# A change to a kernel

A Trainium2 kernel in raw Bass. Each change is traced through the code before it is run; then its result is given, and at the end why.

## The inputs

From the reference program:

~~~python
D_MODEL = 1024
BATCH = 1
SEQ = 1024
DEPTH = 2
N_EVEN = (DEPTH + 1) // 2
N_ODD = DEPTH // 2
HEAD_DIM = 64
ATTN_HEADS = D_MODEL // (2 * HEAD_DIM)
ATTN_KV_HEADS = max(1, ATTN_HEADS // 4)
WINDOW = 128
ATTN_BLOCK = 128
SSM_D_INNER = D_MODEL // 2
SSM_HEAD_DIM = 64
SSM_HEADS = SSM_D_INNER // SSM_HEAD_DIM
SSM_GROUPS = 2
SSM_D_STATE = 128
SSM_CONV = 4
SSM_CHUNK = 128
SSM_CONV_CH = SSM_D_INNER + 2 * SSM_GROUPS * SSM_D_STATE
Q_COLS = ATTN_HEADS * HEAD_DIM
KV_COLS = ATTN_KV_HEADS * HEAD_DIM
MIX_WIDTH = Q_COLS + SSM_D_INNER
IN_COLS = Q_COLS + 2 * KV_COLS + SSM_D_INNER + SSM_CONV_CH + SSM_HEADS
CONV_CH = D_MODEL
CONV_KERNEL = 31
MOE_GROUPS = 4
MOE_EXPERTS_PER_GROUP = 8
MOE_EXPERTS = MOE_GROUPS * MOE_EXPERTS_PER_GROUP
MOE_TOP_K = 2
EXPERT_FF = D_MODEL // 2
MOE_BLOCK = 128
RMS_EPS = 1e-6
LN_EPS = 1e-5
kernel_name = 'hybrid_swa_ssd_conformer_hmoe'
~~~

The reference program's inputs, by name, type and shape:

~~~text
x: float32 [1, 1024, 1024]
mix_norm_g: float32 [1, 1024]
w_in: float32 [1, 1024, 2312]
q_norm_g: float32 [1, 64]
k_norm_g: float32 [1, 64]
attn_sinks: float32 [1, 8]
ssm_conv_w: float32 [1, 4, 1024]
ssm_conv_b: float32 [1, 1024]
ssm_dt_bias: float32 [1, 8]
ssm_a_log: float32 [1, 8]
ssm_d: float32 [1, 8]
ssm_out_norm_g: float32 [1, 512]
w_out: float32 [1, 1024, 1024]
conv_norm_g: float32 [1, 1024]
conv_w_pw1: float32 [1, 1024, 2048]
conv_b_pw1: float32 [1, 2048]
conv_w_dw: float32 [1, 31, 1024]
conv_b_dw: float32 [1, 1024]
conv_ln_g: float32 [1, 1024]
conv_ln_b: float32 [1, 1024]
conv_w_pw2: float32 [1, 1024, 1024]
conv_b_pw2: float32 [1, 1024]
moe_norm_g: float32 [2, 1024]
moe_w_group: float32 [2, 1024, 4]
moe_b_group: float32 [2, 4]
moe_w_expert: float32 [2, 1024, 32]
moe_b_expert: float32 [2, 4, 8]
moe_w_gate_up: float32 [2, 32, 1024, 1024]
moe_w_down: float32 [2, 32, 512, 1024]
~~~

## The kernel

This version passes the check below. Parts that the changes do not touch are left out, as marked.

~~~python
from contextlib import ExitStack
import math
import numpy as np
import concourse.bass as bass
import concourse.mybir as mybir
from concourse.alu_op_type import AluOpType as ALU
F32 = mybir.dt.float32
I32 = mybir.dt.int32
BF16 = mybir.dt.bfloat16
ACT = mybir.ActivationFunctionType
AX = mybir.AxisListType
P = 128
D = 1024
T = 1024
NT = T // P
KD = D // P
DH = 64
# ... lines 18 to 20 left out
DI = 512
CONV_CH = 1024
SCONV = 4
KC = CONV_CH // P
Q0, K0, DT0, Z0, X0 = 0, 512, 768, 776, 1288
# ... lines 26 to 28 left out
CT = D // P
# ... lines 30 to 38 left out
TB = 32
# ... lines 40 to 53 left out
class Link:
    def __init__(self, eng, sem, per=None):
        self.eng, self.sem, self.per, self.base, self.n = eng, sem, per, 0, 0
    def begin(self, turn):
        if self.per is not None and self.n:
            assert self.n == self.per, (self.n, self.per)
        self.base, self.n = turn * self.per, 0
    def __call__(self, ins):
# ... lines 62 to 67 stand in the diff
    if not (isinstance(value, int) and value <= 0):
        eng.wait_ge(sem, value)
def semaphores(nc, ctx, suffix=""):
    made = []
    def clear():
        numbers = sorted(s.num for s in made)
        with nc.Block() as block:
            @block.gpsimd
            def _(pool):
                first = 0
                for n in range(1, len(numbers) + 1):
                    if n == len(numbers) or numbers[n] != numbers[n - 1] + 1:
                        pool.sem_clear(range(numbers[first], numbers[n - 1] + 1))
                        first = n
# ... lines 82 to 86 left out
class Trunk:
    def __init__(self, nc, ins, out):
        self.nc, self.i, self.out = nc, ins, out
    def build(self):
        nc = self.nc
        with ExitStack() as ctx:
            self.ctx = ctx
            sb = lambda name, shape, dt=F32: ctx.enter_context(nc.sbuf_tensor(name, shape, dt))
            self.x = sb("x_res", [P, NT, D])
            self.ident = sb("ident", [P, P])
            self.upper = sb("upper", [P, P])
            self.ones = sb("ones", [P, P])
            self.mhalf = sb("mhalf", [P, 16])
            self.ps = ctx.enter_context(nc.psum_tensor("ps", [P, 8, 512], F32))
# ... lines 101 to 106 stand in the diff
            self.dma_sems = [{n: ctx.enter_context(nc.semaphore(f"{n}_{layer}")) for n in (
                "table_made", "gathered0", "gathered1", "gathered2", "stored0", "stored1", "stored2", "stored3", "stored4", "stored5",
# ... lines 109 to 133 left out
def load_conformer_w(k, sp, c, p):
    wa, wg = conformer_w(k)
    w = k.i["conv_w_pw1"].rearrange("a (k p) n -> p (a k) n", p=P)
    sp.dma_start(wg[:, p, :, :], w[:, :, D + c * P:D + c * P + P]).then_inc(k.w_loaded[p], 16)
    sp.dma_start(wa[:, p, :, :], w[:, :, c * P:c * P + P]).then_inc(k.w_loaded[p], 16)
def load_router(k, sp, n):
    I = k.i
    with k.nc.allow_non_contiguous_dma(reason="router weights and a gain by channel"):
        sp.dma_start(k.w_router[n][:, :, 0:NG], I["moe_w_group"][n].rearrange("(k p) n -> p k n", p=P)).then_inc(k.router_loaded, 16)
        sp.dma_start(k.w_router[n][:, :, NG:NR], I["moe_w_expert"][n].rearrange("(k p) n -> p k n", p=P)).then_inc(k.router_loaded, 16)
        sp.dma_start(k.g_moe[n][:], I["moe_norm_g"][n].rearrange("(k p) -> p k", p=P)).then_inc(k.router_loaded, 16)
        sp.dma_start(k.g_exp[n][:], I["moe_norm_g"][n].rearrange("(p k) -> p k", k=KD)).then_inc(k.router_loaded, 16)
        sp.dma_start(k.b_router[n][:, 0:NG], I["moe_b_group"][n].partition_broadcast(P)).then_inc(k.router_loaded, 16)
        sp.dma_start(k.b_router[n][:, NG:NR], I["moe_b_expert"][n].rearrange("g e -> (g e)").partition_broadcast(P)).then_inc(k.router_loaded, 16)
# ... lines 148 to 154 stand in the diff
        w_in = sb("w_in_sb", [P, KD, Z0])
        w_z = k.early_wd[:, :].rearrange("p (k n) -> p k n", k=KD)
        w_x = k.early_gu[:, 0:KD * CONV_CH].rearrange("p (k n) -> p k n", k=KD)
        w_out = sb("w_out_sb", [P, KD, D])
        par = sb("m_par", [P, KD, ROWS])
        sinks = sb("sinks", [P, NH])
        dt_bias = sb("dt_bias", [P, NS])
        a_coef = sb("a_coef", [P, NS])
        d_skip = sb("d_skip", [P, NS])
# ... lines 164 to 171 stand in the diff
        qk_r = sb("qk_r", [P, 10])
        qn = q_raw
        kd = sb("kd", [P, NKV, 2, DH])
# ... lines 175 to 177 left out
        z = sb("z", [P, DI])
        zs = sb("zs", [P, DI])
# ... lines 180 to 200 left out
        xde = sb("xde", [P, NS, DH])
        xskip = sb("xskip", [P, DI])
        btm = sb("btm", [P, 2 * P])
        state = sb("state", [P, NS, DH])
        y = sb("y", [P, NS, DH])
        y2 = y[:, :, :].rearrange("p h d -> p (h d)")
        sq_q, sq_k = y2, kd[:, 0, :, :].rearrange("p a d -> p (a d)")
        y_ss = sb("y_ss", [P, 1])
# ... lines 209 to 223 stand in the diff
        q_out, kv_out, z_out, x0_out, x1_out = sem("q_out"), sem("kv_out"), sem("z_out"), sem("x0_out"), sem("x1_out")
        qT_ready, xb_out, cb_out, s_out, rows_out, pT_ready = sem("qT_ready"), sem("xb_out"), sem("cb_out"), sem("s_out"), sem("rows_out"), sem("pT_ready")
        pv_out, y_out, yT_ready, x_added = sem("pv_out"), sem("y_out"), sem("yT_ready"), sem("x_added")
        qk_squared, qk_summed, qk_rstd, qk_normed = sem("qk_squared"), sem("qk_summed"), sem("qk_rstd"), sem("qk_normed")
        maxed, sinkm_ready, probs_ready, esink_ready = sem("maxed"), sem("sinkm_ready"), sem("probs_ready"), sem("esink_ready")
# ... lines 229 to 235 left out
        dve_link, act_link, pool_link = sem("dve_link"), sem("act_link"), sem("pool_link")
        waited = sem("waited")
        tile_squared, tile_rstd = sem("tile_squared"), sem("tile_rstd")
        PJ0, PJ1, TR, S4, S5, B6, B7 = 0, 1, 2, 4, 5, 6, 7
# ... lines 240 to 248 left out
        block = ctx.enter_context(nc.Block())
        @block.sync
# ... lines 251 to 269 stand in the diff
            sp.wait_ge(x1_projected, NT)
            load_first_gate_up(k, sp, 0)
        @block.gpsimd
        def _(pool):
            link = Link(pool, pool_link)
            pool.memset(ident[:], 0.0).then_inc(consts, 1)
# ... lines 276 to 286 left out
            def rstd_of(n0, n1):
                link(pool.tensor_scalar(ss[:, n0:n1], ss[:, n0:n1], 1.0 / D, RMS_EPS, ALU.mult, ALU.add))
                pool.tensor_tensor(rstd[:, n0:n1], ss[:, n0:n1], mhalf[:, n0:n1], ALU.pow).then_inc(rstd_ready, 1)
            pool.wait_ge(x_squared, 1)
# ... lines 291 to 304 left out
            pool.wait_ge(x_squared, 2)
            rstd_of(1, 2)
            def take_wait():
                pool.sem_inc(waited, 1)
            def qk_rstd_and_dt(c):
                pool.wait_ge(qk_summed, 2 * c + 2)
                take_wait()
# ... lines 312 to 316 left out
                take_wait()
# ... lines 318 to 326 left out
            pool.wait_ge(x_squared, NT)
            rstd_of(2, NT)
            first = link.n
            def turn(c, p, nxt, nxt2, it):
                link.base, link.n = c * TURN_LINKS_POOL + first, 0
                pool.wait_ge(dec_ready, c + 1)
                pool.wait_ge(cb_out, c + 1)
                pool.tensor_tensor(mt[:, 0:4, :], dec[:, 0:4, :], cbm[:, 0:1, :].to_broadcast([P, 4, P]), ALU.mult).then_inc(mt_ready, 1)
# ... lines 335 to 340 stand in the diff
                    dt_and_rows(c + 1, 1 - p)
                    pool.wait_ge(pv_done, c + 1)
                    take_wait()
                    pool.tensor_copy(v[:, 1 - p, :], kvd[:, P:2 * P]).then_inc(v_ready, 1)
                if p == 0:
                    pool.wait_ge(s_out, 2 * c + 2)
                    take_wait()
                    pool.tensor_copy(mask[:, 0, P:2 * P], mask[:, 1, 0:P]).then_inc(mask_ready, 1)
                pool.wait_ge(y_squared, c + 1)
                take_wait()
                link(pool.tensor_scalar(y_r[:], y_ss[:], 1.0 / DI, RMS_EPS, ALU.mult, ALU.add))
                pool.tensor_tensor(y_r[:], y_r[:], mhalf[:, 0:1], ALU.pow).then_inc(y_rstd, 1)
                if nxt:
# ... lines 354 to 356 left out
            pool.wait_ge(tile_squared, SQUARED_EARLY)
            link(pool.tensor_scalar(k.m_ss[:, 0:SQUARED_EARLY], k.m_ss[:, 0:SQUARED_EARLY], 1.0 / D, RMS_EPS, ALU.mult, ALU.add))
# ... lines 359 to 371 stand in the diff
                    act.wait_ge(x_squared, i)
                act.activation(cb_flat, x[:, i, :], ACT.Square, accum_out=ss[:, i:i + 1]).then_inc(x_squared, 1)
            act.wait_ge(x0_loaded, 16)
            square(0)
            for dst, name in ((sinks, "attn_sinks"), (dt_bias, "ssm_dt_bias"), (a_coef, "ssm_a_log"), (d_skip, "ssm_d")):
                act.dma_start(dst[:], I[name][0, :].partition_broadcast(P)).then_inc(small_loaded, 16)
            def q_evacuate(c):
                act.wait_ge(q_projected, c + 1)
                if not (isinstance(c, int) and c == 0):
                    act.wait_ge(qk_turned, c)
                act.activation(q_raw[:], ps[:, PJ0, :], ACT.Copy).then_inc(q_out, 1)
# ... lines 383 to 386 left out
            def kv_evacuate(c):
                act.wait_ge(kv_projected, c + 1)
# ... lines 389 to 391 left out
                act.activation(kvd[:], ps[:, PJ1, 0:264], ACT.Copy).then_inc(kv_out, 1)
                act.wait_ge(kv_out, c + 1)
                if not (isinstance(c, int) and c == 0):
                    act.wait_ge(qk_turned, c)
                act.activation(sq_k, kvd[:, 0:P], ACT.Square).then_inc(qk_squared, 1)
            def z_evacuate(c):
                act.wait_ge(z_projected, c + 1)
                act.activation(z[:], ps[:, PJ0, :], ACT.Copy).then_inc(z_out, 1)
# ... lines 400 to 439 left out
            act.wait_ge(x_squared, NT)
# ... lines 441 to 452 left out
            def turn(c, p, nxt, nxt2, it):
# ... lines 454 to 457 left out
                act.activation(btm[:], ps[:, TR + 1, 0:256], ACT.Copy).then_inc(xb_out, 1)
# ... lines 459 to 479 left out
            for i in range(SQUARED_EARLY):
                if i:
                    act.wait_ge(tile_squared, i)
# ... lines 483 to 495 stand in the diff
                dve.tensor_reduce(qk_ss[:, NH:NH + NKV], sq_k.rearrange("p (h d) -> p h d", d=DH), AX.X, ALU.add).then_inc(qk_summed, 1)
                dve.wait_ge(qk_rstd, c + 1)
                dve.tensor_tensor(qn[:].rearrange("p (h d) -> p h d", d=DH), q_raw[:].rearrange("p (h d) -> p h d", d=DH),
                                  qk_r[:, 0:8].unsqueeze(2).to_broadcast([P, NH, DH]), ALU.mult).then_inc(qk_normed, 1)
                for g in range(NKV):
                    ins = dve.tensor_scalar(kd[:, g, :, :], kvd[:, g * DH:(g + 1) * DH].unsqueeze(1).to_broadcast([P, 2, DH]),
                                            qk_r[:, 8 + g:9 + g], None, ALU.mult)
                ins.then_inc(qk_normed, 1)
            def convolve(c, p, half):
                dve.wait_ge(x0_out if half == 0 else x1_out, c + 1)
                tiles = range(4 * half, 4 * half + 4)
                for j in range(SCONV):
                    for t in tiles:
                        src, w = cb[:, t, j:j + P], par[:, t, CONV_W + j:CONV_W + j + 1]
                        if j == 0:
                            ins = dve.tensor_scalar(cv[:, t, :], src, w, par[:, t, CONV_B:CONV_B + 1], ALU.mult, ALU.add)
# ... lines 512 to 514 left out
                    if j < SCONV - 1:
                        dve.wait_ge(conv_done, 32 * c + 16 * half + 4 * (j + 1))
            def halo(c, p):
# ... lines 518 to 541 stand in the diff
                for b in range(2):
                    dve.tensor_tensor(s[:, g, 2 * b:2 * b + 2, :], ps[:, S4 + b, :].rearrange("p (j q) -> p j q", j=2),
                                      mask[:, p:p + 1, :].to_broadcast([P, 2, 2 * P]), ALU.add).then_inc(s_masked, 1)
                dve.wait_ge(s_masked, 4 * c + 2 * g + 2)
# ... lines 546 to 552 left out
            def normalise_probs(c, g):
# ... lines 554 to 557 left out
                dve.tensor_tensor(s[:, g, :, :], s[:, g, :, :], rden[:, g, :].unsqueeze(2).to_broadcast([P, 4, 2 * P]), ALU.mult).then_inc(normed, 1)
            def yT_evacuate(c):
# ... lines 560 to 562 left out
                dve.tensor_tensor(yT[:, 4:8, :], ps[:, TR + 1, :].rearrange("p (k t) -> p k t", k=4),
                                  par[:, 4:8, G_SSM:G_SSM + 1].to_broadcast([P, 4, P]), ALU.mult).then_inc(yT_ready, 1)
            def add_to_x(c):
                for half, bank in enumerate(out_banks(c)):
                    dve.wait_ge(o_done, 2 * c + half + 1)
                    dve.tensor_tensor(x[:, at(c), 512 * half:512 * half + 512], ps[:, bank:bank + 1, :],
# ... lines 569 to 576 stand in the diff
                if not (isinstance(c, int) and c < 2):
                    add_to_x(c - 2)
                if not (isinstance(c, int) and c == 0):
                    yT_evacuate(c - 1)
                dve.wait_ge(cb_done, c + 1)
                link(dve.tensor_copy(acum[:], ps[:, B6, 256:264]))
                dve.tensor_tensor(cbm[:], ps[:, B6, 0:256].rearrange("p (g l) -> p g l", g=2),
                                  upper[:, :].unsqueeze(1).to_broadcast([P, 2, P]), ALU.mult).then_inc(cb_out, 1)
# ... lines 585 to 588 left out
                dve.tensor_tensor(xdt[:], xs, dt[:, p, :].unsqueeze(2).to_broadcast([P, NS, DH]), ALU.mult).then_inc(xb_out, 1)
# ... lines 590 to 593 left out
                for g, bank in ((0, B7), (1, B6)):
                    rows = ps[:, bank, :].rearrange("p (h l) -> p h l", h=4)
                    dve.tensor_copy(sm[:, 2, 4 * g:4 * g + 4].unsqueeze(2), rows[:, :, P - 1:P]).then_inc(dve_link, 1)
# ... lines 597 to 613 left out
                dve.tensor_copy(attn_T[p].rearrange("p (j b) t -> p b j t", b=2), ps[:, S4, :].rearrange("p (b j t) -> p b j t", b=2, j=2)).then_inc(pv_out, 1)
# ... lines 615 to 621 left out
                dve.tensor_tensor(state[:], hd(ps[:, B7, :]), state[:], ALU.add).then_inc(y_out, 1)
                link(dve.tensor_tensor(y[:], y[:], hd(xskip[:]), ALU.add))
                dve.wait_ge(zs_ready, c + 1)
                dve.tensor_tensor(y2[:], y[:].rearrange("p h d -> p (h d)"), zs[:], ALU.mult).then_inc(y2_ready, 1)
                dve.wait_ge(y_rstd, c + 1)
# ... lines 627 to 633 stand in the diff
                if nxt:
                    assert link.n == TURN, link.n
            turns(dve, turn)
            yT_evacuate(NT - 1)
            add_to_x(NT - 2)
# ... lines 639 to 649 stand in the diff
                mm.then_inc(done, 1)
            def project_x(c, p, half, bank, done):
                for t in range(4 * half, 4 * half + 4):
                    for j in range(KD):
                        mm = pe.matmul(ps[:, bank, (t % 4) * P:(t % 4 + 1) * P], w_x[:, j, t * P:(t + 1) * P], hT[:, j, :],
# ... lines 655 to 674 stand in the diff
            pe.wait_ge(wx_loaded[1], 16)
            pe.wait_ge(z_out, 1)
            project_x(0, 0, 1, PJ0, x1_projected)
            pe.wait_ge(consts, 14)
            def scores(c, g):
                for h in range(4 * g, 4 * g + 4):
                    r = slice(DH * (h % 2), DH * (h % 2) + DH)
# ... lines 682 to 690 left out
            def turn_y(c):
                pe.wait_ge(ycat_ready, c + 1)
                for j in range(4, KD):
                    mm = pe.transpose(ps[:, TR + j // 4, (j % 4) * P:(j % 4 + 1) * P], ycat[:, j * P:(j + 1) * P], ident[:])
                mm.then_inc(y_turned, 1)
            def project_part(c, p, half, j0, j1):
                bank = out_banks(c)[half]
                for j in range(j0, j1):
# ... lines 699 to 716 stand in the diff
                pe.wait_ge(qk_normed, 2 * c + 2)
                for j in range(4):
                    pe.transpose(ps[:, S4, j * P:(j + 1) * P], qn[:, j * P:(j + 1) * P], ident[:])
                for g in range(NKV):
                    mm = pe.transpose(ps[:, S5, g * P:(g + 1) * P], kd[:, g, :, :].rearrange("p a d -> p (a d)"), ident[:])
                mm.then_inc(qk_turned, 1)
                if nxt:
# ... lines 724 to 732 stand in the diff
                pe.wait_ge(a_ready, c + 1)
                for g in range(2):
                    pe.matmul(ps[:, B6, g * P:(g + 1) * P], sx[:, 4 + g, :], sx[:, 6 + g, :], start=True, stop=True)
                pe.matmul(ps[:, B6, 256:264], upper[:], a[:], start=True, stop=True).then_inc(cb_done, 1)
                pe.wait_ge(qT_ready, 2 * c + 2)
                scores(c, 0)
                if not first:
                    pe.wait_ge(yT_ready, c)
                for t in range(6):
                    mm = pe.transpose(ps[:, TR + t // 4, (t % 4) * P:(t % 4 + 1) * P], sx[:, t, :], ident[:])
                mm.then_inc(xb_turned, 1)
                if nxt:
# ... lines 745 to 751 stand in the diff
                    mm = pe.transpose(ps[:, B7 if h < 4 else B6, (h % 4) * P:(h % 4 + 1) * P], acum[:, h:h + 1].to_broadcast([P, P]), ident[:])
                mm.then_inc(rows_done, 1)
                pe.wait_ge(s_out, 2 * c + 1)
                scores(c, 1)
                if nxt:
                    pe.wait_ge(q_out, c + 2)
                    project(c + 1, 1 - p, PJ0, Z0, X0, z_projected)
# ... lines 759 to 790 left out
                if not nxt:
                    project_part(c - 1, 1 - p, 1, 4, KD)
                if nxt:
# ... lines 794 to 805 stand in the diff
            project_part(NT - 1, 1, 0, 0, 4)
            turn_y(NT - 1)
            project_part(NT - 1, 1, 1, 0, 4)
            pe.wait_ge(yT_ready, NT)
            for half in range(2):
                project_part(NT - 1, 1, half, 4, KD)
def moe(k, layer):
    nc, x, ident, upper, ones, mhalf, ps, I = k.nc, k.x, k.ident, k.upper, k.ones, k.mhalf, k.ps, k.i
# ... lines 814 to 823 left out
    with ExitStack() as ctx:
        sb = lambda name, shape, dt=F32: ctx.enter_context(nc.sbuf_tensor(f"{name}{layer}", shape, dt))
        sem = semaphores(nc, ctx, str(layer))
# ... lines 827 to 846 left out
        ss, rstd = k.m_ss, k.m_rstd
        h = early([P, 4, D])
        xT = sb("xT", [P, 2, KD, P])
# ... lines 850 to 906 left out
        squared, rstd_ready, h_ready, x_turned, x_copied = sem("m_squared"), sem("m_rstd_ready"), sem("m_h_ready"), sem("m_turned"), sem("m_copied")
# ... lines 908 to 915 left out
        dve_link, pool_link = sem("m_dve_link"), sem("m_pool_link")
# ... lines 917 to 921 left out
        turned, xT_ready, gu_done, silu_ready, hh_ready = sem("e_turned"), sem("xT_ready"), sem("gu_done"), sem("silu_ready"), sem("hh_ready")
# ... lines 923 to 933 left out
        LOGITS, TABLE, RANKS, TOTALS, SPREAD = 4, 5, 6, 7, 0
        TRN, GU, Y = 0, 2, 6
        GATE, UP, DOWN = 2, 3, 4
        def load_gate_up(sp, e, p):
            sp.dma_start(wgu[p], w_gu[at(e)].rearrange("a p k n -> p (a k) n")).then_inc(gu_loaded[p], 16)
        def load_down(sp, e, p):
            sp.dma_start(wd[p], w_down[at(e)].rearrange("a p k n -> p (a k) n")).then_inc(wd_loaded[p], 16)
# ... lines 941 to 947 left out
        def _(sp):
# ... lines 949 to 978 left out
            def over(j):
                sp.dma_start(over_slot[:], k.token_slot[bass.ds(j * P, P), :]).then_inc(o_idx, 16)
                e = sp.value_load(over_expert[0:1, at(j)], min_val=0, max_val=NE - 1)
                sp.dma_start(wgu[OVER], w_gu[at(e)].rearrange("a p k n -> p (a k) n")).then_inc(o_w, 16)
                sp.dma_start(wd[OVER], w_down[at(e)].rearrange("a p k n -> p (a k) n")).then_inc(o_w, 16)
# ... lines 984 to 995 left out
        def _(act):
# ... lines 997 to 1001 left out
            for i in range(NT):
                if i == SQUARED_EARLY:
                    act.wait_ge(rstd_ready, 1)
                if i >= 4 and i % 2 == 0:
                    act.wait_ge(h_stored[i // 2 % 2], 16 * (i // 4))
                act.activation(h[:, i % 4, :].rearrange("q (k p) -> q k p", k=KD), x[:, i, :].rearrange("q (p k) -> q k p", k=KD),
                               ACT.Copy, scale=rstd[:, i:i + 1]).then_inc(h_ready, 1)
# ... lines 1009 to 1015 left out
            def y_evacuate(n):
# ... lines 1017 to 1019 left out
                act.activation(y[:, n % YB, :], ps[:, Y + n % 2, 0:D // 4], ACT.Copy).then_inc(y_ready, 1)
# ... lines 1021 to 1037 left out
        def _(pool):
# ... lines 1039 to 1041 left out
            if not EARLY:
                pool.wait_ge(k.router_loaded, 16 * 6 * (layer + 1))
                pool.tensor_tensor(w_router[:, :, :], w_router[:, :, :], g_moe[:, :].unsqueeze(2).to_broadcast([P, KD, NR]), ALU.mult).then_inc(scaled, 1)
# ... lines 1045 to 1047 left out
            pool.tensor_tensor(rstd[:, late], ss[:, late], mhalf[:, late], ALU.pow).then_inc(rstd_ready, 1)
# ... lines 1049 to 1091 left out
            pool.tensor_tensor(V[:], M_flat, slot_next[:].unsqueeze(2).to_broadcast([P, 2 * NT, NE]), ALU.mult).then_inc(v_ready, 1)
# ... lines 1093 to 1100 left out
            pool.wait_ge(turned, 1)
# ... lines 1102 to 1104 left out
            for q in range(NE):
                for n in range(first_of[q], last_of[q] + 1):
                    scatter(n)
                    if n == first_of[q] and q + 1 + XB < NE:
                        pool.wait_ge(turned, q + 2)
# ... lines 1110 to 1234 left out
        def _(dve):
# ... lines 1236 to 1328 left out
            rows = ps[:, RANKS, 0:P // TB * NE].rearrange("p (b e) -> p b e", e=NE)
# ... lines 1330 to 1418 left out
C_GAIN, C_BA, C_BG, C_BDW, C_LNG, C_LNB, C_ROWS = TAPS, TAPS + 1, TAPS + 2, TAPS + 3, TAPS + 4, TAPS + 5, TAPS + 6
def load_conformer_rows(k, sp):
    I = k.i
# ... lines 1422 to 1424 left out
        for half in range(2):
            sp.dma_start(k.c_rows[C_ROWS * half + at0:C_ROWS * half + at0 + n, :], src[:, D // 2 * half:D // 2 * half + D // 2]).then_inc(k.rows_loaded, 16)
def conformer(k):
    nc, x, ident, mhalf, ps, I = k.nc, k.x, k.ident, k.mhalf, k.ps, k.i
# ... lines 1429 to 1453 left out
    with ExitStack() as ctx:
        sb = lambda name, shape, dt=F32: ctx.enter_context(nc.sbuf_tensor(name, shape, dt))
        sem = semaphores(nc, ctx)
        w_pw2 = sb("w_pw2", [P, KD, D])
        conv = sb("conv", [P, CT, T])
        hT = sb("c_hT", [P, KD, T])
        u = k.early_gu[:, 0:2 * CT * (HS + STREAM)].rearrange("p (s c t) -> p s c t", s=2, c=CT)
        wa, wg = conformer_w(k)
        par = sb("par", [P, CT, C_ROWS])
        gs = sb("gs", [P, CT, PAIRS])
        ss, rstd = sb("c_ss", [P, NT]), sb("c_rstd", [P, NT])
# ... lines 1465 to 1479 left out
        rows_turned, par_ready, x_sum, squared, rstd_ready, scale_ready = (sem(n) for n in (
            "rows_turned", "par_ready", "c_x_sum", "c_squared", "c_rstd_ready", "c_scale_ready"))
        y_loaded = [sem(f"c_y_loaded{i}_") for i in range(NT)]
        turned, hT_low, hT_high, pool_link = sem("c_turned"), sem("hT_low"), sem("hT_high"), sem("c_pool_link")
# ... lines 1484 to 1645 left out
        def _(act):
            junk = sig[:, :, :].rearrange("p a t -> p (a t)")
            act.wait_ge(rows_turned, 1)
            turned_rows = ps[:, PARAM, 0:CT * C_ROWS].rearrange("p (j h n) -> p h j n", h=2, n=C_ROWS)
            for half in range(2):
                act.activation(par[:, CT // 2 * half:CT // 2 * half + CT // 2, :], turned_rows[:, half, :, :], ACT.Copy).then_inc(par_ready, 1)
            act.wait_ge(par_ready, 2)
# ... lines 1653 to 1657 left out
            def spread(i):
                act.wait_ge(rstd_ready, i + 1)
                if i >= 2:
                    act.wait_ge(turned, i - 1)
                act.activation(by_stream(scale[:, i % 2, :]), in_turn(ident[:]), ACT.Copy, scale=rstd[:, i:i + 1]).then_inc(scale_ready, 1)
            def hT_evacuate(i):
                act.wait_ge(turned, i + 1)
                for j in range(4, KD):
                    act.activation(hT_tile(j, i), by_stream(ps[:, TURN1 + 2 * (i % 2) + 1, (j - 4) * P:(j - 3) * P]), ACT.Copy,
                                   scale=par[:, j, C_GAIN:C_GAIN + 1]).then_inc(hT_high, 1)
            def products(n):
# ... lines 1669 to 1672 left out
                for m in range(added_taps(n)):
                    q = PAIRS - 1 - m
                    for s in range(2):
                        act.activation(in_turn(prod[:, m, 0:2 * (k1 - k0)])[:, s, :], dd[:, s, q + k0:q + k1], ACT.Copy,
                                       scale=par[:, c, 2 * q - 1 + s:2 * q + s]).then_inc(prod_ready, 1)
            def sigmoid(n):
# ... lines 1679 to 1682 left out
                act.activation(sig[:, n % 2, :], ps[:, GATE, :], ACT.Sigmoid, bias=par[:, c, C_BG:C_BG + 1]).then_inc(sig_ready, 1)
            def normalise(i):
                act.wait_ge(nb_ready, i + 1)
                if i >= 2:
                    act.wait_ge(turned2, i - 1)
                un = un_of(i)
                for half in range(2):
                    act.activation(un[:, 2 * half:2 * half + 2, :], ps[:, TURN1 + half, :].rearrange("p (a t) -> p a t", a=2), ACT.Identity,
                                   bias=nb[:, i:i + 1], scale=rs[:, i:i + 1]).then_inc(un_ready, 1)
            def silu(i):
# ... lines 1693 to 1696 left out
                for j in range(CT):
                    act.activation(yT[:, j, :], ps[:, TURN2 + j // 4, (j % 4) * P:(j % 4 + 1) * P], ACT.Silu,
                                   bias=par[:, j, C_LNB:C_LNB + 1], scale=par[:, j, C_LNG:C_LNG + 1]).then_inc(yT_ready, 1)
# ... lines 1700 to 1736 left out
        def _(pool):
# ... lines 1738 to 1740 left out
            for i in range(NT):
                pool.wait_ge(squared, i + 1)
                link(pool.tensor_scalar(ss[:, i:i + 1], ss[:, i:i + 1], 1.0 / D, RMS_EPS, ALU.mult, ALU.add))
                pool.tensor_tensor(rstd[:, i:i + 1], ss[:, i:i + 1], mhalf[:, 0:1], ALU.pow).then_inc(rstd_ready, 1)
            pool.wait_ge(turned, NT)
            for i in range(NT):
                pool.dma_start(x[:, i, :], I["conv_b_pw2"][0, :].partition_broadcast(P), accum_op=ALU.add).then_inc(biased, 16)
# ... lines 1748 to 1766 left out
            pool.tensor_tensor(w_router[:, :, :], w_router[:, :, :], g_moe[:, :].unsqueeze(2).to_broadcast([P, KD, NR]), ALU.mult).then_inc(r_scaled, 1)
# ... lines 1768 to 1773 left out
        def _(dve):
# ... lines 1775 to 1781 left out
            def hT_evacuate(i):
                dve.wait_ge(turned, i + 1)
                dve.tensor_tensor(hT[:, 0:4, HALF * (i // HT):HALF * (i // HT) + HALF].rearrange("p j (s t) -> p j s t", s=2)[:, :, :, P // 2 * (i % HT):P // 2 * (i % HT) + P // 2],
                                  ps[:, TURN1 + 2 * (i % 2), :].rearrange("p (j s t) -> p j s t", j=4, s=2),
                                  par[:, 0:4, C_GAIN:C_GAIN + 1].unsqueeze(3).to_broadcast([P, 4, 2, P // 2]), ALU.mult).then_inc(hT_low, 1)
# ... lines 1787 to 1860 left out
            for i in range(NT):
                combine(i)
                if i == 1:
                    dve.wait_ge(par_ready, 2)
                    pairs = par[:, :, 1:TAPS].rearrange("p c (q a) -> p c q a", a=2)
                    dve.tensor_copy(gs[:, :, 0:1], par[:, :, 0:1]).then_inc(gs_ready, 1)
# ... lines 1867 to 1895 left out
INPUTS = ["x", "mix_norm_g", "w_in", "q_norm_g", "k_norm_g", "attn_sinks", "ssm_conv_w", "ssm_conv_b",
          "ssm_dt_bias", "ssm_a_log", "ssm_d", "ssm_out_norm_g", "w_out", "conv_norm_g", "conv_w_pw1",
# ... lines 1898 to 1910 stand in the diff
    Trunk(nc, aps, out).build()
    r = run_bass_kernel_spmd(nc, [arrays], core_ids=[0])
    return r.results[0]["out"]
~~~

## The check

Each version is built for the chip and then run in the instruction-level simulator with its race detector on. The run must end, and the outputs must be finite and agree with the reference within bounds. A version can fail by a data race, a semaphore race, a deadlock, NaN or inf, wrong values, a read of memory that it has not written, or a refusal by the build. The simulator fills memory that was never written with NaN and refuses most reads of bytes that still belong to an earlier tile.

## Change 1, to the kernel above

~~~diff
--- before.py
+++ after.py
@@ -62,6 +62,7 @@
         self.n += 1
         ins.then_inc(self.sem, 1)
         self.eng.wait_ge(self.sem, self.base + self.n)
+G_IN, CONV_B, CONV_W, G_SSM, G_QK, ROWS = 0, 1, 2, 6, 7, 8
 def at(i, n=1):
     return bass.ds(i, n)
 def wait(eng, sem, value):
@@ -101,6 +102,7 @@
             self.rows_loaded = ctx.enter_context(nc.semaphore("rows_loaded"))
             self.router_loaded = ctx.enter_context(nc.semaphore("router_loaded"))
             self.w_loaded = [ctx.enter_context(nc.semaphore(f"w_loaded{p}_")) for p in range(2)]
+            self.rstd_rows = nc.dram_tensor("rstd_by_tile", (NT, P), F32).ap()
             self.token_slot = nc.dram_tensor("token_slot", (MAX_OVER * P, 1), I32).ap()
             self.hbuf = nc.dram_tensor("h_rows", (T, D), F32).ap()
             self.ybuf = nc.dram_tensor("y_rows", (2 * T, D), F32).ap()
@@ -148,7 +150,6 @@
 def mixer(k):
     nc, x, ident, upper, ones, mhalf, ps = k.nc, k.x, k.ident, k.upper, k.ones, k.mhalf, k.ps
     I = k.i
-    G_IN, CONV_B, CONV_W, G_SSM, G_QK, ROWS = 0, 1, 2, 6, 7, 8
     with ExitStack() as ctx:
         sb = lambda name, shape, dt=F32: ctx.enter_context(nc.sbuf_tensor(name, shape, dt))
         sem = semaphores(nc, ctx)
@@ -164,8 +165,9 @@
         mask = sb("mask", [P, 2, 2 * P])
         ss = sb("ss", [P, NT])
         rstd = sb("rstd", [P, NT])
-        hn = sb("hn", [P, D])
-        hT = hn[:, :].rearrange("p (k t) -> p k t", k=KD)
+        hT = sb("m_hT", [P, KD, P])
+        xT = sb("m_xT", [P, KD, P])
+        rstd_rows = sb("rstd_rows", [P, NT, P])
         q_raw = sb("q_raw", [P, NH * DH])
         kvd = sb("kvd", [P, 264])
         qk_ss = sb("qk_ss", [P, 10])
@@ -209,15 +211,15 @@
         y_r = sb("y_r", [P, 1])
         ycat = sb("ycat", [P, D])
         yT = sb("m_yT", [P, KD, P])
-        rows = ycat[0:ROWS, :]
         attn_T = (yT[:, 0:4, :], ycat[:, 0:DI].rearrange("p (k t) -> p k t", k=4))
         x0_loaded, x1_loaded, x_loaded, small_loaded = sem("x0_loaded"), sem("x1_loaded"), sem("x_loaded"), sem("small_loaded")
-        wq_loaded, wkv_loaded, wz_loaded, wx_loaded = sem("wq_loaded"), sem("wkv_loaded"), sem("wz_loaded"), [sem("wx0_loaded"), sem("wx1_loaded")]
-        rows_loaded, rows_turned, par_ready = sem("m_rows_loaded"), sem("m_rows_turned"), sem("m_par_ready")
+        wq_loaded, wkv_loaded, wz_loaded, wx_loaded = [sem("wq0_loaded"), sem("wq1_loaded")], sem("wkv_loaded"), sem("wz_loaded"), [sem("wx0_loaded"), sem("wx1_loaded")]
+        par_loaded, xT_loaded, xT_scaled = sem("m_par_loaded"), sem("m_xT_loaded"), sem("m_xT_scaled")
+        rstd_turned, rstd_stored, rstd_spread = sem("rstd_turned"), sem("rstd_stored"), sem("rstd_spread")
         wo_loaded = sem("wo_loaded")
         consts, ident_ready, act_consts = sem("consts"), sem("ident_ready"), sem("act_consts")
-        x_squared, rstd_ready, hn_ready, hT_ready = sem("x_squared"), sem("rstd_ready"), sem("hn_ready"), sem("hT_ready")
-        hn_turned, qk_turned, q_projected, kv_projected = sem("hn_turned"), sem("qk_turned"), sem("q_proj"), sem("kv_proj")
+        x_squared, rstd_ready, hT_ready = sem("x_squared"), sem("rstd_ready"), sem("hT_ready")
+        qk_turned, q_projected, kv_projected = sem("qk_turned"), sem("q_proj"), sem("kv_proj")
         z_projected, x0_projected, x1_projected = sem("z_proj"), sem("x0_proj"), sem("x1_proj")
         xb_turned, cb_done, scored, rows_done, probs_turned = sem("xb_turned"), sem("cb_done"), sem("scored"), sem("rows_done"), sem("probs_turned")
         pv_done, y_done, y_turned, o_done = sem("pv_done"), sem("y_done"), sem("y_turned"), sem("o_done")
@@ -251,19 +253,34 @@
         def _(sp):
             tiles = I["x"].rearrange("b (c p) d -> p (b c) d", p=P)
             w = I["w_in"].rearrange("a (k p) n -> p (a k) n", p=P)
+            w_q = w_in[:, :, Q0:K0].rearrange("p (h k) n -> p h k n", h=2)
             sp.dma_start(x[:, 0, :], tiles[:, 0, :]).then_inc(x0_loaded, 16)
-            sp.dma_start(w_in[:, :, Q0:K0], w[:, :, 0:512]).then_inc(wq_loaded, 16)
+            sp.dma_start(xT[:], I["x_turned"][0]).then_inc(xT_loaded, 16)
+            for half in range(2):
+                sp.dma_start(w_q[:, half, :, :], w[:, 4 * half:4 * half + 4, 0:512]).then_inc(wq_loaded[half], 16)
             sp.dma_start(w_in[:, :, K0:DT0], w[:, :, 512:768]).then_inc(wkv_loaded, 16)
             sp.dma_start(w_in[:, :, DT0:Z0], w[:, :, 2304:2312]).then_inc(wkv_loaded, 16)
+            sp.dma_start(w_z, w[:, :, 768:1280]).then_inc(wz_loaded, 16)
             sp.dma_start(x[:, 1, :], tiles[:, 1, :]).then_inc(x1_loaded, 16)
-            sp.dma_start(w_z, w[:, :, 768:1280]).then_inc(wz_loaded, 16)
+            sp.wait_ge(hT_ready, 2)
+            sp.dma_start(xT[:], I["x_turned"][1]).then_inc(xT_loaded, 16)
             for half in range(2):
                 sp.dma_start(w_x[:, :, 512 * half:512 * half + 512], w[:, :, 1280 + 512 * half:1792 + 512 * half]).then_inc(wx_loaded[half], 16)
             sp.dma_start(x[:, 2:NT, :], tiles[:, 2:NT, :]).then_inc(x_loaded, 16)
             for g in range(NKV):
                 sp.dma_start(w_out[DH * g:DH * g + DH, 0:4, :], I["w_out"][0, 4 * DH * g:4 * DH * g + 4 * DH, :].rearrange("(k p) n -> p k n", p=DH)).then_inc(wo_loaded, 16)
             sp.dma_start(w_out[:, 4:8, :], I["w_out"][0, DI:D, :].rearrange("(k p) n -> p k n", p=P)).then_inc(wo_loaded, 16)
+            sp.wait_ge(hT_ready, 4)
+            sp.dma_start(xT[:], I["x_turned"][2]).then_inc(xT_loaded, 16)
+            sp.wait_ge(rstd_ready, 3)
+            with nc.allow_non_contiguous_dma(reason="roots by tile"):
+                sp.dma_start(k.rstd_rows.rearrange("n p -> p n")[:, 2:NT], rstd[:, 2:NT]).then_inc(rstd_stored, 16)
+            sp.wait_ge(rstd_stored, 16)
+            sp.dma_start(rstd_rows[:, 2:NT, :].rearrange("p n t -> p (n t)"), k.rstd_rows[2:NT, :].rearrange("n p -> (n p)").partition_broadcast(P)).then_inc(rstd_spread, 16)
             load_router(k, sp, 0)
+            for c in range(3, NT):
+                sp.wait_ge(hT_ready, 2 * c)
+                sp.dma_start(xT[:], I["x_turned"][c]).then_inc(xT_loaded, 16)
             sp.wait_ge(z_projected, NT)
             load_first_down(k, sp, 0)
             sp.wait_ge(x0_projected, NT)
@@ -335,6 +352,10 @@
                 pool.tensor_tensor(mt[:, 4:8, :], dec[:, 4:8, :], cbm[:, 1:2, :].to_broadcast([P, 4, P]), ALU.mult).then_inc(mt_ready, 1)
                 pool.wait_ge(xb_out, 2 * c + 2)
                 pool.tensor_tensor(xde[:], xdt[:], se[:, 1, :].unsqueeze(2).to_broadcast([P, NS, DH]), ALU.mult).then_inc(xde_ready, 1)
+                if nxt2:
+                    pool.wait_ge(xT_loaded, 16 * (c + 3))
+                    take_wait()
+                    pool.tensor_tensor(xT[:], xT[:], par[:, :, G_IN:G_IN + 1].to_broadcast([P, KD, P]), ALU.mult).then_inc(xT_scaled, 1)
                 if nxt:
                     qk_rstd_and_dt(c + 1)
                     pool.wait_ge(rows_done, c + 1)
@@ -359,13 +380,7 @@
             pool.tensor_tensor(k.m_rstd[:, 0:SQUARED_EARLY], k.m_ss[:, 0:SQUARED_EARLY], mhalf[:, 0:SQUARED_EARLY], ALU.pow).then_inc(tile_rstd, 1)
         @block.scalar
         def _(act):
-            for row, name, n in ((G_IN, "mix_norm_g", 1), (CONV_B, "ssm_conv_b", 1)):
-                act.dma_start(rows[row:row + 1, :], I[name]).then_inc(rows_loaded, 16)
-            act.dma_start(rows[CONV_W:CONV_W + SCONV, :], I["ssm_conv_w"][0]).then_inc(rows_loaded, 16)
-            for n in range(2):
-                act.dma_start(rows[G_SSM:G_SSM + 1, DI * n:DI * n + DI], I["ssm_out_norm_g"]).then_inc(rows_loaded, 16)
-                act.dma_start(rows[G_QK:G_QK + 1, DH * n:DH * n + DH], I["q_norm_g"]).then_inc(rows_loaded, 16)
-                act.dma_start(rows[G_QK:G_QK + 1, P + DH * n:P + DH * n + DH], I["k_norm_g"]).then_inc(rows_loaded, 16)
+            act.dma_start(par[:], I["mixer_rows"]).then_inc(par_loaded, 16)
             cb_flat = sx[:, :, :].rearrange("p k t -> p (k t)")
             def square(i):
                 if i:
@@ -483,13 +498,15 @@
                 act.activation(cv[:, :, :].rearrange("p k t -> p (k t)"), x[:, i, :], ACT.Square, accum_out=k.m_ss[:, i:i + 1]).then_inc(tile_squared, 1)
         @block.vector
         def _(dve):
-            def normalise(c, p):
-                dve.tensor_scalar(hn[:, :].unsqueeze(1), x[:, at(c), :], rstd[:, at(c)], None, ALU.mult).then_inc(hn_ready, 1)
-            def hT_evacuate(c, p):
-                dve.wait_ge(hn_turned, c + 1)
+            def scale_first(c):
+                dve.wait_ge(xT_loaded, 16 * c + 16)
+                link(dve.tensor_tensor(xT[:], xT[:], par[:, :, G_IN:G_IN + 1].to_broadcast([P, KD, P]), ALU.mult))
+            def normalise(c, row):
                 for half in range(2):
-                    dve.tensor_tensor(hT[:, 4 * half:4 * half + 4, :], ps[:, TR + half, :].rearrange("p (k t) -> p k t", k=4),
-                                      par[:, 4 * half:4 * half + 4, G_IN:G_IN + 1].to_broadcast([P, 4, P]), ALU.mult).then_inc(hT_ready, 1)
+                    dve.tensor_tensor(hT[:, 4 * half:4 * half + 4, :], xT[:, 4 * half:4 * half + 4, :], row.to_broadcast([P, 4, P]), ALU.mult).then_inc(hT_ready, 1)
+            def normalise_first(c):
+                dve.wait_ge(rstd_turned, c + 1)
+                normalise(c, ps[:, B6 + c, 0:P].unsqueeze(1))
             def qk_norm(c):
                 dve.wait_ge(qk_squared, 2 * c + 2)
                 dve.tensor_reduce(qk_ss[:, 0:NH], sq_q.rearrange("p (h d) -> p h d", d=DH), AX.X, ALU.add).then_inc(qk_summed, 1)
@@ -518,24 +535,20 @@
                 dve.wait_ge(conv_done, 32 * (c + 1))
                 dve.tensor_copy(cb[:, :, 0:SCONV - 1], cb[:, :, P:P + SCONV - 1]).then_inc(halo_ready, 1)
             link = Link(dve, dve_link)
-            dve.wait_ge(rstd_ready, 1)
-            normalise(0, 0)
-            dve.wait_ge(rows_turned, 1)
-            turned = ps[:, S4, 0:KD * ROWS].rearrange("p (k n) -> p k n", k=KD)
-            dve.tensor_copy(par[:, :, 0:G_QK], turned[:, :, 0:G_QK]).then_inc(par_ready, 1)
-            dve.tensor_copy(par[:, 0:2, G_QK:ROWS], turned[:, 0:2, G_QK:ROWS]).then_inc(par_ready, 1)
-            dve.wait_ge(par_ready, 2)
-            hT_evacuate(0, 0)
+            dve.wait_ge(par_loaded, 16)
+            scale_first(0)
+            normalise_first(0)
+            dve.wait_ge(hT_ready, 2)
             qk_norm(0)
+            scale_first(1)
             convolve(0, 0, 0)
             dve.wait_ge(x1_projected, 1)
-            dve.wait_ge(rstd_ready, 2)
-            normalise(1, 1)
-            hT_evacuate(1, 1)
+            normalise_first(1)
             convolve(0, 0, 1)
             halo(0, 0)
-            dve.wait_ge(rstd_ready, 3)
             dve.wait_ge(small_loaded, 16 * 4)
+            dve.wait_ge(rstd_spread, 16)
+            BEFORE, TURN = link.n, 15
             BEFORE, TURN = 0, 15
             def scores(c, p, g):
                 dve.wait_ge(scored, 2 * c + g + 1)
@@ -569,8 +582,6 @@
                                       x[:, at(c), 512 * half:512 * half + 512], ALU.add).then_inc(x_added, 1)
             def turn(c, p, nxt, nxt2, it):
                 link.base, link.n = c * TURN + BEFORE, 0
-                if nxt and not (isinstance(c, int) and c == 0):
-                    hT_evacuate(c + 1, 1 - p)
                 dve.wait_ge(qk_turned, c + 1)
                 dve.tensor_scalar(qT[:], ps[:, S4, :].rearrange("p (j q) -> p j q", j=4), par[:, 0, G_QK:G_QK + 1], DH ** -0.5, ALU.mult, ALU.mult).then_inc(qT_ready, 1)
                 dve.tensor_scalar(kT[:, :, p, :], ps[:, S5, 0:256].rearrange("p (j q) -> p j q", j=2), par[:, 1, G_QK:G_QK + 1], None, ALU.mult).then_inc(qT_ready, 1)
@@ -627,7 +638,8 @@
                 dve.tensor_scalar(ycat[:, DI:D], y2[:], y_r[:], None, ALU.mult).then_inc(ycat_ready, 1)
                 if nxt2:
                     dve.wait_ge(x1_projected, c + 2)
-                    normalise(c + 2, p)
+                    dve.wait_ge(xT_scaled, c + 1)
+                    normalise(c + 2, rstd_rows[:, at(c + 2), :])
                 if nxt:
                     convolve(c + 1, 1 - p, 1)
                     halo(c + 1, 1 - p)
@@ -639,11 +651,6 @@
             add_to_x(NT - 1)
         @block.tensor
         def _(pe):
-            def turn_hn(c, p):
-                pe.wait_ge(hn_ready, c + 1)
-                for j in range(KD):
-                    mm = pe.transpose(ps[:, TR + j // 4, (j % 4) * P:(j % 4 + 1) * P], hn[:, j * P:(j + 1) * P], ident[:])
-                mm.then_inc(hn_turned, 1)
             def project(c, p, bank, n0, n1, done):
                 for j in range(KD):
                     mm = pe.matmul(ps[:, bank, 0:n1 - n0], hT[:, j, :], w_z[:, j, :] if n0 == Z0 else w_in[:, j, n0:n1], start=(j == 0), stop=(j == KD - 1))
@@ -655,20 +662,22 @@
                                        start=(j == 0), stop=(j == KD - 1))
                 mm.then_inc(done, 1)
             pe.wait_ge(ident_ready, 1)
-            pe.wait_ge(rows_loaded, 16 * 9)
-            for j in range(KD):
-                n = ROWS if j < 2 else G_QK
-                mm = pe.transpose(ps[:, S4, j * ROWS:j * ROWS + n], rows[0:n, j * P:(j + 1) * P], ident[0:n, 0:n])
-            mm.then_inc(rows_turned, 1)
-            turn_hn(0, 0)
-            pe.wait_ge(hT_ready, 2)
-            pe.wait_ge(wq_loaded, 16)
-            project(0, 0, PJ0, Q0, K0, q_projected)
+            def turn_rstd(c):
+                pe.wait_ge(rstd_ready, c + 1)
+                pe.transpose(ps[:, B6 + c, 0:P], rstd[:, c:c + 1].to_broadcast([P, P]), ident[:]).then_inc(rstd_turned, 1)
+            turn_rstd(0)
+            for half in range(2):
+                pe.wait_ge(hT_ready, half + 1)
+                pe.wait_ge(wq_loaded[half], 16)
+                for j in range(4 * half, 4 * half + 4):
+                    mm = pe.matmul(ps[:, PJ0, :], hT[:, j, :], w_in[:, j, Q0:K0], start=(j == 0), stop=(j == KD - 1))
+            mm.then_inc(q_projected, 1)
             pe.wait_ge(wkv_loaded, 32)
             project(0, 0, PJ1, K0, Z0, kv_projected)
             pe.wait_ge(wz_loaded, 16)
             pe.wait_ge(q_out, 1)
             project(0, 0, PJ0, Z0, X0, z_projected)
+            turn_rstd(1)
             pe.wait_ge(wx_loaded[0], 16)
             pe.wait_ge(kv_out, 1)
             project_x(0, 0, 0, PJ1, x0_projected)
@@ -699,18 +708,14 @@
                     mm = pe.matmul(ps[:, bank, :], attn_T[p][:, j, :] if j < 4 else yT[:, j, :], w_out[:, j, 512 * half:512 * half + 512], start=(j == 0), stop=(j == KD - 1))
                 if j1 == KD:
                     mm.then_inc(o_done, 1)
-            def project_out(c, p, nxt=None):
+            def project_out(c, p):
                 pe.wait_ge(wo_loaded, 16 * 3)
                 pe.wait_ge(pv_out, c + 1)
                 pe.wait_ge(yT_ready, c + 1)
-                project_part(c, p, 0, 0, KD)
-                if nxt is not None:
-                    turn_hn(*nxt)
-                project_part(c, p, 1, 0, KD)
+                for half in range(2):
+                    project_part(c, p, half, 0, KD)
             def turn(c, p, nxt, nxt2, it):
                 first, second = isinstance(c, int) and c == 0, isinstance(c, int) and c < 2
-                if first:
-                    turn_hn(c + 1, 1 - p)
                 if not first:
                     pe.wait_ge(pv_out, c)
                     pe.wait_ge(y_out, c)
@@ -724,9 +729,6 @@
                     pe.wait_ge(x1_out, c + 1)
                     pe.wait_ge(hT_ready, 2 * c + 4)
                     project(c + 1, 1 - p, PJ0, Q0, K0, q_projected)
-                if first:
-                    pe.wait_ge(x0_out, 1)
-                    project(c + 1, 1 - p, PJ1, K0, Z0, kv_projected)
                 if not first:
                     turn_y(c - 1)
                 pe.wait_ge(sx_ready, c + 1)
@@ -745,7 +747,7 @@
                     pe.wait_ge(x0_out, c + 1)
                 if not second:
                     pe.wait_ge(x_added, 2 * c - 2)
-                if nxt and not first:
+                if nxt:
                     project(c + 1, 1 - p, PJ1, K0, Z0, kv_projected)
                 pe.wait_ge(cb_out, c + 1)
                 for h in range(NS):
@@ -794,12 +796,9 @@
                     pe.wait_ge(z_out, c + 2)
                     project_x(c + 1, 1 - p, 1, PJ0, x1_projected)
                     pe.wait_ge(x0_out, c + 2)
-                if not first:
-                    if nxt:
-                        pe.wait_ge(y_out, c + 1)
-                        project_out(c - 1, 1 - p, (c + 2, p) if nxt2 else None)
-                elif nxt2:
-                    turn_hn(c + 2, p)
+                if nxt and not first:
+                    pe.wait_ge(y_out, c + 1)
+                    project_out(c - 1, 1 - p)
             turns(pe, turn)
             pe.wait_ge(pv_out, NT)
             pe.wait_ge(y_out, NT)
@@ -1898,13 +1897,23 @@
           "conv_b_pw1", "conv_w_dw", "conv_b_dw", "conv_ln_g", "conv_ln_b", "conv_w_pw2", "conv_b_pw2",
           "moe_norm_g", "moe_w_group", "moe_b_group", "moe_w_expert", "moe_b_expert", "moe_w_gate_up",
           "moe_w_down"]
+def turned_layouts(inputs):
+    x_turned = np.asarray(inputs["x"]).reshape(NT, P, KD, P).transpose(0, 3, 2, 1)
+    rows = np.zeros((ROWS, D), np.float32)
+    rows[G_IN] = np.asarray(inputs["mix_norm_g"]).reshape(D)
+    rows[CONV_B] = np.asarray(inputs["ssm_conv_b"]).reshape(D)
+    rows[CONV_W:CONV_W + SCONV] = np.asarray(inputs["ssm_conv_w"]).reshape(SCONV, D)
+    rows[G_SSM] = np.tile(np.asarray(inputs["ssm_out_norm_g"]).reshape(DI), 2)
+    rows[G_QK, 0:P] = np.tile(np.asarray(inputs["q_norm_g"]).reshape(DH), 2)
+    rows[G_QK, P:2 * P] = np.tile(np.asarray(inputs["k_norm_g"]).reshape(DH), 2)
+    return {"x_turned": x_turned, "mixer_rows": rows.reshape(ROWS, KD, P).transpose(2, 1, 0)}
 def kernel(**inputs):
     import concourse.bacc as bacc
     from concourse.bass_utils import run_bass_kernel_spmd
     nc = bacc.Bacc("TRN2", target_bir_lowering=False, num_devices=1, dynamic_dma_scratch_size=8192)
     arrays, aps = {}, {}
-    for name in INPUTS:
-        a = np.ascontiguousarray(inputs[name])
+    for name, a in list({n: inputs[n] for n in INPUTS}.items()) + list(turned_layouts(inputs).items()):
+        a = np.ascontiguousarray(a)
         arrays[f"in_{name}"] = a
         aps[name] = nc.dram_tensor(f"in_{name}", a.shape, mybir.dt.from_np(a.dtype), kind="ExternalInput").ap()
     out = nc.dram_tensor("out", (1, T, D), F32, kind="ExternalOutput").ap()
~~~

### Trace

1. The diff in order.
   - `G_IN ... ROWS` moves to module level.
   - DRAM `rstd_by_tile` (NT, P) is added.
   - `hn` with its view `hT` gives way to separate `m_hT`, `m_xT` and `rstd_rows`, each 4096 B per partition.
   - `rows` (a view of `ycat`) goes. `wq_loaded` is split in two. `par_loaded`, `xT_loaded`, `xT_scaled`, `rstd_turned`, `rstd_stored` and `rstd_spread` are new; `hn_ready`, `hn_turned`, `rows_turned`, `par_ready` and `m_rows_loaded` go.
   - SP: loads of `xT` per tile, halves of w_q, the rstd round trip through DRAM.
   - Pool: scales `xT` by the gain for tile c+2.
   - ACT: one load of `par`.
   - DVE: `scale_first`, `normalise`, `normalise_first`; new prologue; `BEFORE, TURN = link.n, 15` added above `BEFORE, TURN = 0, 15`.
   - PE: `turn_hn` gone, `turn_rstd` into B6 and B7, first q projection in halves, kv projection of tile 1 moved later.
   - Host: `turned_layouts`.

2. Host layouts. `reshape(NT, P, KD, P).transpose(0, 3, 2, 1)` turns (tile, token, k, channel) into (tile, channel, k, token), which is `xT` [P, KD, P]. `rows.reshape(ROWS, KD, P).transpose(2, 1, 0)` is [P, KD, ROWS], the shape of `par`. Every column of `par` is written. G_SSM is tiled twice over 512, and q and k norm are tiled twice over 64, as the nine removed DMAs did. Values agree.

3. `xT` slot. Tile 0 brings `xT_loaded` to 16; `scale_first(0)` waits 16 and scales in place; `normalise` reads and brings `hT_ready` to 2. SP waits `hT_ready, 2`, then loads tile 1 (32); `scale_first(1)` waits 32. Tile 2 loads after `hT_ready, 4`, giving 48; Pool in turn 0 waits 16*(0+3)=48. Tile 3 loads after `hT_ready` 6, reached by `normalise(2)` in turn 0; Pool in turn 1 waits 64. The last, c=7, waits 14, which turn 4 reaches; Pool in turn 5 waits 128, and `nxt2` ends there. Each load has landed before the next is issued, so one semaphore counts them safely. Pool's read of `par` is ordered through `hT_ready` 4, which follows DVE's `par_loaded` wait.

4. `hT` slot. `normalise(c + 2)` follows `dve.wait_ge(x1_projected, c + 2)`. The x1 projection is the last PE reader of tile c+1, and matmuls complete in program order. PE's first read of tile c+1 waits `hT_ready, 2 * c + 4`. For tile 0, half 0 needs `hT_ready` 1 and half 1 needs 2, matching the two increments. Closed.

5. The roots. `rstd[:, c:c+1].to_broadcast([P, P])` transposed gives out[j, i] = rstd[i] in B6 (c=0) and B7 (c=1). DVE waits `rstd_turned` c+1 and reads one PSUM and one SBUF tensor, which is legal. B6 is next written for `cb_done`, after PE has waited `hT_ready`, 4 in turn 0; B7 later still. For tiles 2 to 7, SP waits `rstd_ready, 3`, stores, waits 16, loads broadcast, and DVE waits `rstd_spread, 16`. Columns 0 and 1 of `rstd_rows` are never written, and the reads start at c+2 = 2. The removed `dve.wait_ge(rstd_ready, 3)` is implied by the spread wait, so `add_to_x` still follows all squares.

6. Could SP block something needed? Before `hT_ready, 2` the q, kv, z weights and x tile 1 are issued; before `hT_ready, 4` w_x and the remaining x tiles are issued. `hT_ready` 4 needs `x1_projected` 1, which needs only issued loads. `rstd_ready` 3 needs `x_squared` NT. No cycle appears in the printed lines.

7. PE turn 0. The kv projection of tile 1 goes into PJ1 after `pe.wait_ge(x0_out, c + 1)`, so the earlier x0 result has been evacuated. TR loses its `hn` users. The guard for `xb_turned` at c > 0 stays `yT_ready, c`. Closed as far as printed.

8. The link counter on DVE. `Link.__call__` increments `dve_link` and waits `self.base + self.n`. Before the change no printed prologue line of DVE used `link`, so BEFORE = 0 was right. Now `scale_first` runs twice, each with `link(dve.tensor_tensor(xT...))`: values 1 and 2, waits 1 and 2. At the turns `dve_link` stands at 2.

9. Which BEFORE holds? The new text is
   `BEFORE, TURN = link.n, 15`
   `BEFORE, TURN = 0, 15`.
   The second is an unchanged context line, executed last, so BEFORE is 0. Each turn then sets `link.base, link.n = c * TURN + BEFORE, 0`. In turn 0 the base is 0 while the semaphore is 2; in turn 1 the base is 15 and the semaphore 17. `assert link.n == TURN` counts only calls inside the turn, so it does not notice.

10. What do the waits now guard? First link of turn 0: `link(dve.tensor_copy(acum[:], ...))` waits `dve_link` >= 1, already met by 2. Later, `link(dve.tensor_tensor(y[:], y[:], hd(xskip[:]), ALU.add))`: if it is the m-th increment of the turn, it waits for m, while the value before it completes may already be m+1. The wait passes with the add in flight. Next comes `dve.wait_ge(zs_ready, c + 1)`, by its name an ACT result, then `dve.tensor_tensor(y2[:], y[:]..., zs[:], ALU.mult)`, which reads `y`.

11. Does anything else order that pair? Both are on DVE, in program order. The Trainium skill's VectorE page says that the DRAIN does not make a same-engine read-after-write safe, and that AWS's compiler treats it as needing a semaphore. Nothing printed between the add and the multiply waits for the add: its own completion is signalled only through `dve_link`. The multiply's read of `y` is therefore unordered with the add's write. The other linked pairs of the turn have the same lag of two.

12. Is it instead a semaphore race? All visible increments of `dve_link` come from DVE in its own order, with no clear during the block. The thresholds are merely two low, so the lost order is between memory accesses. No wait becomes harder to meet, so there is no hang. The prologue's own links are exact.

13. Space: 8192 B more per partition net. The total cannot be formed from the printed lines.

14. Weighing. The new staging through `xT`, `hT`, `rstd_rows` and the banks closes. The stale `BEFORE = 0` does not: from turn 0 the linked waits on DVE pass two increments early, and the read of `y` after its add is unordered. That holds on every schedule, so the race detector is expected to report it before any value is compared. Wrong values would be only a consequence, and a space refusal is only possible. The forecast is a data race.

Verdict before the run: it fails with a data race (chance of passing: 5 in 100).

### Result

The version failed with a data race.

~~~text
RaceCondition: Single-core race (core 0)
READ(m) without proper synchronization with prior op WRITE(m) which is DVE instruction #54, but this READ is only synchronized with DVE instructions through #53.
Prior Instruction I-895 : DVE TensorTensor wait:S[s_out]>=1 out=[dt.float32@m_set:[[8, 128], [1, 4]]] in=[dt.float32@m_set:[[8, 128], [1, 4]], dt.float32@sinks_set:[[8, 128], [1, 2], [2, 2]]] op=AluOpType.max  update:S[dve_link]++1
Current Instruction I-897 : DVE TensorTensor wait:S[dve_link]>=3 out=[dt.float32@sinkm_set:[[8, 128], [1, 4]]] in=[dt.float32@sinks_set:[[8, 128], [1, 2], [2, 2]], dt.float32@m_set:[[8, 128], [1, 4]]] op=AluOpType.subtract  update:S[sinkm_ready]++1
~~~

## Trying a fix

Step 9 found the stale `BEFORE = 0`. I-895 writes `m` and increments `dve_link`; I-897 reads `m` after `S[dve_link]>=3`, but the two prologue links make that threshold 5, so DVE #54 is not covered. The repair keeps `BEFORE = link.n`.

~~~diff
--- before.py
+++ after.py
@@ -550,5 +550,4 @@
             dve.wait_ge(rstd_spread, 16)
             BEFORE, TURN = link.n, 15
-            BEFORE, TURN = 0, 15
             def scores(c, p, g):
                 dve.wait_ge(scored, 2 * c + g + 1)
~~~

With `BEFORE` at 2 every linked wait of a turn counts its own increment, so the write of `m` completes before the read. The turn still makes 15 links, and the values stay reachable. The risk is a second fault behind the first, in the staging of `xT` and `rstd_rows`, in left-out lines or in the SBUF total. The printed waits close, and the build reached simulation, so this weighs little. Chance of passing: 91 in 100.

The patched version passed the check.

The run confirms that the wait bases were the fault and that no second one was hidden from the simulator; the patched version was not run on a chip. The patch cures it: each linked wait again counts its own increment. It gives up no part of the change and adds no order beyond what the links meant. One assignment serves all turns of DVE, and Pool already takes its base from `first = link.n`, so no other printed place needs mending.

## Why change 1 failed

The deciding rule is that a same-engine read-after-write on VectorE needs a wait or an explicit drain; it comes from the message and from the Trainium skill's VectorE page, which measured stale reads between consecutive operations without a semaphore. Before the change no printed prologue line used the link, so a base of 0 made each wait cover its producer. A chip could read a stale `m`; this kernel was not run on one.

The trace in hindsight. Steps 8 and 9 decided it, and both hold. Steps 10 and 11 followed a later pair, the add into `y` and the multiply that reads it; the message names the earlier `m` pair, which step 11 covered only as "The other linked pairs of the turn have the same lag of two". The lines that issue the `m` pair are left out, so only the message could name it. For the `y` pair a race is likely, but no run shows it. The patched version's pass settles the doubts in steps 3 to 7 and 13 for the simulator: the `xT` slot, the roots in B6 and B7, the queue order and the space.

To carry over. When a change adds calls to a counting link before a loop whose waits start from a fixed base, recount the increments before the loop and check which assignment of the base is executed last.
